# A change to a kernel

A Trainium2 kernel in raw Bass. Each change is traced through the code before it is run; then its result is given, and at the end why.

## The inputs

From the reference program:

~~~python
D_MODEL = 1024
BATCH = 1
SEQ = 256
DEPTH = 1
N_MIXERS = 2
ATT_HEADS = 8
ATT_HEAD_DIM = D_MODEL // ATT_HEADS
MOBA_BLOCK = 256
MOBA_TOPK = 3
MOBA_QUERY_CHUNK = 32
MLSTM_HEADS = 8
MLSTM_DV = D_MODEL // MLSTM_HEADS
MLSTM_DQK = MLSTM_DV // 2
MLSTM_CHUNK = 64
GATE_SOFTCAP = 15.0
D_FF = 4 * D_MODEL
RMS_EPS = 1e-6
N_ATTN_LAYERS = (DEPTH + N_MIXERS - 1) // N_MIXERS
N_MLSTM_LAYERS = DEPTH // N_MIXERS
DEPTH_2 = 2
CHUNK = 64
Q_BLOCK = 128
HEAD_DIM = 64
CONV_WIDTH = D_MODEL // 2
LRU_WIDTH = D_MODEL // 2
CONV_GROUPS = CONV_WIDTH // HEAD_DIM
LRU_HEADS = LRU_WIDTH // HEAD_DIM
SHORT_CONV_K = 3
LRU_CONV_K = 4
RG_C = 8.0
SB_HEADS = D_MODEL // HEAD_DIM
D_FF_2 = ((8 * D_MODEL // 3 + 255) // 256) * 256
N_MOD = 6
EPS = 1e-6
_drawn_inputs = setup_inputs
def setup_inputs(seed=0):
    out = dict(first_inputs(seed))
    for name, value in second_inputs(seed + 1).items():
        if name != "x":
            out[name + "_2"] = value
    return out
def setup_inputs(seed=0):
    import zlib
    import numpy as np
    out = dict(_drawn_inputs(seed))
    spreads = {}
    factors = {'l0_ada_b_2': 2.716,
     'l0_mix_norm_2': 8.0,
     'l0_conv_b_b_2': 64.0,
     'l0_rg_a_w_2': 3.487,
     'l0_rg_a_b_2': 64.0,
     'l0_rg_x_b_2': 64.0,
     'l0_ffn_norm_2': 64.0,
     'l1_ada_b_2': 4.141,
     'l1_mix_norm_2': 64.0,
     'l1_q_norm_2': 64.0,
     'l1_k_norm_2': 64.0,
     'l1_ffn_norm_2': 64.0,
     'l1_w_qkv_2': 2.669,
     'l1_w_out_2': 2.672}
    for name, (base, spread) in spreads.items():
        noise = np.random.default_rng([zlib.crc32(name.encode()), seed]).standard_normal(out[name].shape)
        drawn = base * np.exp(spread * noise) if base else spread * noise
        out[name] = __import__('jax').numpy.asarray(drawn.astype(out[name].dtype))
    for name, factor in factors.items():
        out[name] = (out[name] * factor).astype(out[name].dtype)
    return out
~~~

## The kernel

This version passes the check below. Parts that the changes do not touch are left out, as marked.

~~~python
from contextlib import ExitStack
import concourse.bass as bass
from concourse import mybir
F32 = mybir.dt.float32
F32R = mybir.dt.float32r
ALU = mybir.AluOpType
ACT = mybir.ActivationFunctionType
AX = mybir.AxisListType
P = 128
TOK = 256
NT = TOK // P
D = 1024
KB = D // P
CH = 512
HALF = 256
UNIT = 2048
PART = UNIT // 2
SLOTS = 4
# ... lines 19 to 23 left out
SB_DH = D // SB_HEADS
# ... lines 25 to 29 left out
F_SG = 2816
NJ_MLP = F_MLP // CH
NJ_SG = F_SG // 256
# ... lines 33 to 39 left out
U_QKV2 = U_SG0 + 3 * NJ_SG
U_WOUT1 = U_QKV2 + 12
U_SG1 = U_WOUT1 + 4
U_END = U_SG1 + 3 * NJ_SG
R_CONV_A, R_CONV_B, R_CONV_BIAS, R_RG_A, R_RG_X, R_LAMBDA, N_ROWS = 0, 3, 7, 8, 9, 10, 11
def steps(text):
    return [(s[0], int(s[1:])) for s in text.split()]
ATT_STEPS = steps("""L1 U0 H2 L2 U1 H3 E0 L3 U2 H4 T0 L4 U3 H5 L5 E1 X0 G0 G1 U4 H6 L6 Y0 U5 H7 E2 S0 L7 G2 G3 G4 U6 H8 A0 S1 L8
# ... lines 48 to 55 stand in the diff
    P25 W7 L28 V4 V5 C7 O2 H29 L29 P26 V6 V7 O3 H30 L30 P27 H31 L31 P28 H32 P29 H33 P30""")
# ... lines 57 to 63 stand in the diff
OUT_HI_FIRST = ((0, 1), (1, 1), (0, 0), (1, 0))
def plus(base, i, per):
    return base if i is None else i * per + base
def block_program(nc, a, out):
    ctx = ExitStack()
    with ctx:
        def sb(name, shape, dt=F32):
            return ctx.enter_context(nc.sbuf_tensor(name, shape, dt))
        def ps(name, shape):
            return ctx.enter_context(nc.psum_tensor(name, shape, F32))
        def sem(name):
            return ctx.enter_context(nc.semaphore(name))
# ... lines 76 to 79 left out
        mod = sb("mod", [P, 6 * D])
        gate_ffn = sb("gate_ffn", [P, D])
        x = sb("x", [P, NT, D])
        xn = sb("xn", [P, NT, D])
        aT = sb("aT", [P, 2, KB, TOK], F32R)
        aT_hi, aT_lo = aT[:, 0, :, :], aT[:, 1, :, :]
        hT_hi = sb("hT_hi", [P, 4, TOK], F32R)
        hT_lo = sb("hT_lo", [P, 4, TOK], F32R)
# ... lines 88 to 91 left out
        ones = sb("ones", [P, P])
        neg_dist = sb("neg_dist", [P, SC])
        sb_mask = sb("sb_mask", [P, P])
        cols = sb("cols", [P, LB, 16])
        silu_c = sb("silu_c", [P, KB])
        rg_w = sb("rg_w", [P, 2, LB, P])
        lam = sb("lam", [P, 10, LB])
        sums = sb("sums", [P, 2])
        half_sums = sb("half_sums", [P, 4])
# ... lines 101 to 106 stand in the diff
        qk_rstd = sb("qk_rstd", [P, 16])
        att_max = sb("att_max", [P, 4, 2])
        att_nmax = sb("att_nmax", [P, 4, 2])
        att_sum = sb("att_sum", [P, 4, 2])
        att_rsum = sb("att_rsum", [P, 4, 2])
        tokbuf = scratch[:, 0:2048].rearrange("p (c t n) -> p c t n", c=2, t=NT)
        qkT = scratch[:, 2048:6144].rearrange("p (b n) -> p b n", n=TOK)
        vtok = scratch[:, 6144:8192].rearrange("p (t n) -> p t n", t=NT)
# ... lines 115 to 120 stand in the diff
        probT = ada_flat[:, 0:HEADS * SC].rearrange("p (h n) -> p h n", h=HEADS)
        rows = scratch[0:N_ROWS, 8192:8192 + LRU]
        c_rows = scratch[0:KB, 8192 + LRU:8192 + LRU + P]
        xn_flat = xn[:, :, :].rearrange("p t n -> p (t n)")
        mix_slot = [ada_raw[:, 2, 0:D], ada_raw[:, 2, D:UNIT], xn[:, 0, :], xn[:, 1, :],
                    ada_flat[:, UNIT + D:2 * UNIT], gate_ffn[:, :]]
# ... lines 127 to 146 left out
        acc = ps("acc", [P, 4, CH])
        ub = ps("ub", [P, 2, CH])
# ... lines 149 to 158 left out
        def pair_out(p):
            bank = acc[:, p // 2, :] if p < 4 else ub[:, p // 2 - 2, :]
            return bank[:, (p % 2) * TOK:(p % 2 + 1) * TOK]
        def out_pairs(n):
            b = slice(2 * n, 2 * n + 2)
            if n < 2:
                return acc[:, n, :].rearrange("p (b n) -> p b n", n=TOK), hT_hi[:, b, :], hT_lo[:, b, :]
            return ub[:, n - 2, :].rearrange("p (b n) -> p b n", n=TOK), aT_hi[:, b, :], aT_lo[:, b, :]
# ... lines 167 to 173 stand in the diff
            return banks.rearrange("p a (b n) -> p a b n", n=TOK)
        def blocks_of(banks):
            return banks.rearrange("p a (b n) -> p b a n", n=TOK)
        NORMS_T = 3, 5
        def norm_banks(k, t):
            if k in NORMS_T:
# ... lines 180 to 186 stand in the diff
        rows_loaded = sem("rows_loaded")
        small_loaded = sem("small_loaded")
# ... lines 189 to 193 left out
        w_used = sem("w_used")
        half_done = sem("half_done")
        tile0_done = sem("tile0_done")
        mix_loaded = [sem(f"mix_loaded{n}") for n in range(6)]
        mix_used = sem("mix_used")
        ada_loaded = [sem(f"ada_loaded{n}") for n in range(6)]
        ada_bias = sem("ada_bias")
# ... lines 201 to 206 stand in the diff
        dve_chain = sem("dve_chain")
        act_chain = sem("act_chain")
# ... lines 209 to 212 left out
        sq_done = sem("sq_done")
        sq_half = sem("sq_half")
        var_done = sem("var_done")
        x_half = sem("x_half")
        norm_scaled = sem("norm_scaled")
        rstd_done = sem("rstd_done")
# ... lines 219 to 222 left out
        x_ready = sem("x_ready")
# ... lines 224 to 296 left out
        T0 = {"qkv1": 0, "win": 1, "qkv2": 2}
        SG_U = (U_SG0, U_SG1)
        S0 = {0: 0, 1: NJ_SG - 1}
        def parts_to(u, i=None, per=0):
            return plus(2 * u, i, 2 * per)
# ... lines 302 to 305 left out
        def _(sp):
            def load_part(v, n, src, i, per):
                if v >= SLOTS:
                    sp.wait_ge(lo_done, plus(v - SLOTS + 1, i, 2 * per))
                dst = w_raw[:, v % SLOTS, :].rearrange("p (k n) -> p k n", n=n)
# ... lines 311 to 332 left out
            def load_ada(slot, rb, cols_of, before=None, i=None, per=0):
                if before is not None:
                    sp.wait_ge(ada_used, plus(before, i, per))
                layer, third = cols_of
                src = ada_w[layer][:, bass.ds(rb, 1), third * UNIT:(third + 1) * UNIT]
# ... lines 338 to 455 left out
        def _(pool):
            n_chain = [0]
            def chained(ins):
                n_chain[0] += 1
                ins.then_inc(pool_chain, 1)
                pool.wait_ge(pool_chain, n_chain[0])
            def start_sums(layer, third, dst=None):
                c = slice(third * UNIT, (third + 1) * UNIT)
                dst = mod[:, c] if dst is None else dst
                chained(pool.memset(dst, 0.0))
                pool.dma_start(dst[0:1, :], ada_b[layer][:, c]).then_inc(ada_bias, 16)
            n_rstd = [0]
            def row_rstd(tiles=(0, 1)):
                for t in tiles:
                    n_rstd[0] += 1
                    pool.wait_ge(sq_done, n_rstd[0])
                    chained(pool.tensor_scalar(var[:, t:t + 1], sums[:, t:t + 1], 1.0 / D, EPS, ALU.mult, ALU.add))
                    pool.tensor_tensor(rstd[:, t:t + 1], var[:, t:t + 1], half[:, 0:1], ALU.pow).then_inc(rstd_done, 1)
            n_half = [0]
            def half_var(t, h):
                n_half[0] += 1
                n_rstd[0] += 1
                pool.wait_ge(sq_half, n_half[0])
                pool.tensor_scalar(var[:, t:t + 1], half_sums[:, 2 * t + h:2 * t + h + 1], EPS, None,
                                   ALU.add).then_inc(var_done, 1)
# ... lines 481 to 495 left out
            for lo, n, q0 in ((0, P, 0), (P, TOK, P)):
                part = neg_dist[:, lo:lo + n]
# ... lines 498 to 508 left out
            half_var(1, 0)
            half_var(0, 0)
            half_var(0, 0)
            half_var(1, 1)
            half_var(1, 0)
            row_rstd()
# ... lines 515 to 526 stand in the diff
            def chained(ins):
                n_chain[0] += 1
                ins.then_inc(act_chain, 1)
                act.wait_ge(act_chain, n_chain[0])
            def split_hi(u, i=None, per=0):
                if u >= U_END:
                    return
                for v in range(2 * u, 2 * u + 2):
                    split_part(v, i, per)
            def split_part(v, i=None, per=0):
                act.wait_ge(w_loaded[v % SLOTS], plus(16 * (v // SLOTS + 1), i, 16 * 2 * per // SLOTS))
                if v >= SLOTS:
                    act.wait_ge(w_used, plus(v - SLOTS + 1, i, 2 * per))
                act.activation(w_hi[:, v % SLOTS, :], w_raw[:, v % SLOTS, :], ACT.Copy).then_inc(hi_done, 1)
# ... lines 541 to 543 left out
            n_sq = [0]
            def row_square(t, src):
                n_sq[0] += 1
                act.activation(squares[:, t, :], src, ACT.Square, accum_out=sums[:, t:t + 1]).then_inc(sq_done, 1)
            def half_rstd(t, h, first):
                n_sq[0] += 1
                act.wait_ge(sq_done, n_sq[0])
                act.wait_ge(var_done, first)
# ... lines 552 to 557 stand in the diff
            n_norm = [0]
            def norm(u, layer=None, parts=(0, 0, 0, 0)):
                k = n_norm[0]
                n_norm[0] += 1
                ada_parts(layer, parts[0], parts[1])
                for t in range(NT):
                    act.wait_ge(x_ready, 2 * (k - 1) + t + 1)
                    row_square(t, x[:, t, :])
                    if k == 4:
                        split_part(2 * u + 2 + t)
                    if t == 0 or k == 4:
                        ada_parts(layer, parts[1 + t], parts[2 + t])
                    if t == 0 and k == 4:
                        norm_hi(k, 0)
                if k in (3, 5):
                    norm_hi(k, 0)
                if k in (3, 5):
                    split_hi(u + 1)
                    ada_parts(layer, parts[2], parts[3])
                norm_hi(k, 1)
            def norm_hi(k, t):
                for g in range(2):
                    act.wait_ge(nT_done, 4 * k + 2 * t + g + 1)
                    act.activation(aT_hi[:, 4 * g:4 * g + 4, t * P:(t + 1) * P],
                                   norm_banks(k, t)[g].rearrange("p (b n) -> p b n", n=P), ACT.Copy).then_inc(n_hi, 1)
            def ada_parts(layer, n0, n1):
                for n in range(n0, n1):
                    c = ADA_ORDER[layer][n]
                    if layer and c == 10:
                        act.wait_ge(x_ready, 8)
                    act.wait_ge(ada_sum, 12 * layer + n + 1)
                    dst = mod[:, c * CH:(c + 1) * CH] if c < 10 else gate_ffn[:, (c - 10) * CH:(c - 9) * CH]
                    act.activation(dst, sum_bank(12 * layer + n), ACT.Copy).then_inc(ada_out, 1)
            def copy_chunk(u, bank, ct):
# ... lines 592 to 594 left out
                act.activation(tokbuf[:, ct % 2, 0, :], bank, ACT.Copy).then_inc(chunk_a, 1)
            def copy_features(u, bank, dst, b):
                act.wait_ge(w_used, parts_to(u + 2))
                act.activation(dst[:, b:b + 3:2, :], bank.rearrange("p (b n) -> p b n", n=TOK), ACT.Copy).then_inc(cT_a, 1)
            def copy_T(dst, ct, b, scale=1.0):
                act.wait_ge(cT0, ct + 1)
                act.activation(dst[:, b:b + 2, :], chunk_banks(ct)[:, 0, :].rearrange("p (b n) -> p b n", n=TOK),
                               ACT.Copy, scale=scale).then_inc(cT_a, 1)
            def copy_v(u, n):
                act.wait_ge(w_used, parts_to(u + 2))
                act.activation(vtok[:, 0, n * CH:(n + 1) * CH], acc[:, 2 * n, :], ACT.Copy).then_inc(v_a, 1)
            act.dma_start(gain[0:1, 0, :], gains[0].rearrange("(a n) -> a n", a=1)).then_inc(gain_loaded[0], 16)
            def first_norm(u):
# ... lines 608 to 610 left out
                for t in range(NT):
                    act.wait_ge(x_loaded[t], 16)
                    row_square(t, x[:, t, :])
                    act.wait_ge(sq_done, n_sq[0])
                    chained(act.activation(log_var[:, t:t + 1], sums[:, t:t + 1], ACT.Ln, scale=1.0 / D, bias=eps[:, 0:1]))
                    act.activation(rstd[:, t:t + 1], log_var[:, t:t + 1], ACT.Exp, scale=-0.5).then_inc(rstd_done, 1)
# ... lines 617 to 622 stand in the diff
                elif step == "X":
                    act.wait_ge(cols_T, 1)
                    act.activation(cols[:, :, 0:N_ROWS], ub[:, 0, 0:64].rearrange("p (b r) -> p b r", r=16)[:, :, 0:N_ROWS],
                                   ACT.Copy).then_inc(cols_done, 1)
                    act.activation(silu_c[:, :], ub[:, 0, 64:64 + KB], ACT.Silu).then_inc(cols_done, 1)
# ... lines 628 to 630 left out
                    act.activation(lam[:, 1, :], lam[:, 0, :], ACT.Exp, scale=-1.0).then_inc(lam_exp, 1)
# ... lines 632 to 639 left out
                elif step == "A":
                    act.wait_ge(s_max, n + 1)
                    r = n % 4
                    for t, lo, w in ((0, 0, P), (1, P, TOK)):
                        act.activation(prob[:, r, lo:lo + w], prob[:, r, lo:lo + w], ACT.Exp, scale=DH ** -0.5,
                                       bias=att_nmax[:, r, t:t + 1], accum_out=att_sum[:, r, t:t + 1]).then_inc(s_exp, 1)
# ... lines 646 to 742 left out
            for step, n in LRU_STEPS:
# ... lines 744 to 768 left out
                elif step == "J":
                    act.wait_ge(lru_p, 1)
                    for b in range(LB):
                        last = act.activation(conv_a[:, b, :], uT[:, 4 + b, :], ACT.Copy,
                                              scale=cols[:, b, R_CONV_A + 2:R_CONV_A + 3])
# ... lines 774 to 776 left out
                elif step == "G":
                    dst, row, done = ((gate_r, R_RG_A, lru_r), (gate_i, R_RG_X, lru_i))[n]
# ... lines 779 to 804 left out
            def swiglu(layer):
                u, j0, g0 = SG_U[layer], H0[layer], S0[layer]
                def hi(j, i=None):
                    act.wait_ge(h_ready, plus(j0 + j + 1, i, 2))
                    act.activation(hT_hi[:, hT_blocks(j), :], sg_h, ACT.Copy).then_inc(hT_hi_done, 1)
                def first():
# ... lines 811 to 815 left out
                    act.activation(hT_hi[:, hT_blocks(0), :], blocks_in(acc[:, 0:1, :])[:, 0],
                                   ACT.Copy).then_inc(hT_hi_done, 1)
                def one(v, j, i=None):
# ... lines 819 to 821 left out
                    act.wait_ge(w_used, parts_to(v + 1, i, 6))
                    act.wait_ge(act_h, plus(j0 + j, i, 2))
                    act.activation(sg_gate, ub[:, :, TOK:], ACT.Copy).then_inc(g_rest, 1)
# ... lines 825 to 829 left out
                    act.wait_ge(w_used, parts_to(v + 2, i, 6))
                    act.activation(sg_up, tp[:, :, TOK:], ACT.Copy).then_inc(u_rest, 1)
                    split_part(2 * v + 7, i, 6)
                    hi(j, i)
                    if i is None and j == NJ_SG - 1:
                        return
                    split_part(2 * v + 8, i, 6)
                first()
                one(u + 2, 1)
                with act.Fori(0, (NJ_SG - 3) // 2) as i:
# ... lines 840 to 850 stand in the diff
                elif step == "Q":
                    act.wait_ge(w_used, parts_to(U_QKV2 + 2 * n + 2))
# ... lines 853 to 856 left out
                elif step == "N":
                    act.wait_ge(qk_ss_done, n + 1)
                    chained(act.activation(qk_rstd[:, :], qk_ss[:, :], ACT.Ln, scale=1.0 / SB_DH, bias=eps[:, 0:1]))
                    act.activation(qk_rstd[:, :], qk_rstd[:, :], ACT.Exp, scale=-0.5).then_inc(qk_rstd_done, 1)
# ... lines 861 to 866 left out
                elif step == "G":
# ... lines 868 to 870 left out
                    z = ub[:, :, 0:SC]
                    act.activation(stick_keep.rearrange("p (h n) -> p h n", h=2), z, ACT.Sigmoid,
                                   scale=-SB_DH ** -0.5).then_inc(z_keep, 1)
                    if n >= 2:
# ... lines 875 to 880 stand in the diff
                elif step == "O":
# ... lines 882 to 888 stand in the diff
            n_chain = [0]
            def chained(ins):
                n_chain[0] += 1
                ins.then_inc(dve_chain, 1)
                dve.wait_ge(dve_chain, n_chain[0])
            def split_lo(u, i=None, per=0):
                if u >= U_END:
                    return
                for v in range(2 * u, 2 * u + 2):
                    split_part(v, i, per)
            def split_part(v, i=None, per=0):
                dve.wait_ge(hi_done, hi_count(v, i, per))
                n = v % SLOTS
                dve.tensor_tensor(w_lo[:, n, :], w_raw[:, n, :], w_hi[:, n, :].bitcast(F32),
                                  ALU.subtract).then_inc(lo_done, 1)
# ... lines 904 to 908 left out
            n_norm, n_rstd = [0], [0]
            def norm_scale(t, g):
                chained(dve.tensor_tensor(xn[:, t, :], x[:, t, :], g, ALU.mult))
            def norm_rows(t, g, shift):
                n_rstd[0] += 1
                dve.wait_ge(rstd_done, n_rstd[0])
                src, op, by = (x[:, t, :], ALU.mult, g) if shift is None else (xn[:, t, :], ALU.add, shift)
                for g in range(2):
                    c = slice(g * CH, (g + 1) * CH)
                    dve.scalar_tensor_tensor(xn[:, t, c], src[:, c], rstd[:, t:t + 1], by[:, c], ALU.mult,
                                             op).then_inc(xn_done, 1)
            def norm_lo(t, q):
                k = n_norm[0]
                n_norm[0] += t * q
                dve.wait_ge(n_hi, 4 * k + 2 * t + q + 1)
                part = (slice(None), slice(4 * q, 4 * q + 4), slice(t * P, (t + 1) * P))
                bank_lo(aT_lo[part], aT_hi[part], norm_banks(k, t)[q].rearrange("p (b n) -> p b n", n=P)).then_inc(n_lo, 1)
            half = slice(0, CH), slice(CH, D)
            def scaled(t, h, g):
# ... lines 928 to 932 left out
            def gained(t, h, g):
                c = half[h]
                return dve.tensor_tensor(xn[:, t, c], x[:, t, c], g[:, c], ALU.mult)
# ... lines 936 to 964 left out
            def win_norm(u, g_post, g, shift):
                def residual(t):
# ... lines 967 to 970 left out
                    added(t, 1).then_inc(x_ready, 1)
                    dve.wait_ge(x_half, 3 + t)
                    gained(t, 0, g)
                    dve.wait_ge(x_ready, 3 + t)
                    gained(t, 1, g).then_inc(norm_scaled, 1)
                dve.wait_ge(sq_half, 5)
                scaled(0, 0, g_post)
                dve.wait_ge(sq_done, n_rstd[0] + 1)
                scaled(0, 1, g_post).then_inc(post_scaled, 1)
                residual(0)
                dve.wait_ge(half_done, 2)
                scaled(1, 0, g_post).then_inc(post_scaled, 1)
                dve.wait_ge(norm_scaled, 1)
                norm_rows(0, g, shift)
                dve.wait_ge(sq_half, 7)
                scaled(1, 1, g_post).then_inc(post_scaled, 1)
                norm_lo(0, 0)
                residual(1)
                norm_lo(0, 1)
                dve.wait_ge(norm_scaled, 2)
                norm_rows(1, g, shift)
                split_part(2 * u + 2)
# ... lines 993 to 998 stand in the diff
                part = columns(n)
                chained(dve.tensor_tensor(xn[:, t, part], acc_tile(t)[:, part], g[:, part], ALU.mult))
            def add_gated(t, n=None):
                part = columns(n)
                return dve.tensor_tensor(x[:, t, part], x[:, t, part], xn[:, t, part], ALU.add)
            def gated(t, g, n=None):
                gate(t, g, n)
                return add_gated(t, n)
            def gated_out(n, u_end, g_mod):
                dve.wait_ge(half_done, n)
                gated(0, g_mod, 0).then_inc(x_ready, 1)
                dve.wait_ge(tile0_done, n + 1)
                gated(0, g_mod, 1).then_inc(x_ready, 1)
                dve.wait_ge(half_done, n + 1)
# ... lines 1013 to 1036 stand in the diff
                for t in range(NT):
                    gated(t, g_mod, 0)
                dve.wait_ge(tile0_done, n + 1)
                gated(0, g_mod, 1).then_inc(x_ready, 1)
                dve.wait_ge(x_ready, 2 * n + 1)
                norm_scale(0, g)
                dve.wait_ge(w_used, parts_to(u_end))
                gated(1, g_mod, 1).then_inc(x_ready, 1)
                if out:
                    dve.wait_ge(ada_out, out)
                norm_rows(0, g, shift)
                split_part(2 * u_end + 1)
                dve.wait_ge(x_ready, 2 * n + 2)
                norm_scale(1, g)
                norm_lo(0, 0)
                norm_lo(0, 1)
                norm_rows(1, g, shift)
                split_part(2 * u_end + 2)
                norm_lo(1, 0)
                split_part(2 * u_end + 3)
                norm_lo(1, 1)
            def ada(slot, loads, third, col, before, i=None, per=0, step=0, src=None, dst=None):
                dve.wait_ge(ada_loaded[slot], plus(16 * loads, i, 16 * step))
                if before:
                    dve.wait_ge(ada_used, plus(before, i, per))
                part = mod[:, third * UNIT:(third + 1) * UNIT] if dst is None else dst
                dve.scalar_tensor_tensor(part, ada_slot[slot] if src is None else src, silu_c[:, bass.ds(col, 1)], part,
                                         ALU.mult, ALU.add).then_inc(ada_used, 1)
            def ada_mix(n):
# ... lines 1066 to 1069 left out
                if n >= 2:
                    dve.wait_ge(mix_used, n - 1)
# ... lines 1072 to 1084 stand in the diff
                    dve.wait_ge(cT1, ct - 1)
                dve.tensor_copy(tokbuf[:, ct % 2, 1, :], bank).then_inc(chunk_v, 1)
            def copy_features(u, bank, dst, b):
                dve.wait_ge(w_used, parts_to(u + 2))
                dve.tensor_copy(dst[:, b + 1:b + 4:2, :], bank.rearrange("p (b n) -> p b n", n=TOK)).then_inc(cT_v, 1)
            def copy_T(dst, ct, b, scale=1.0):
                dve.wait_ge(cT1, ct + 1)
                dve.tensor_scalar(dst[:, b + 2:b + 4, :], chunk_banks(ct)[:, 1, :].rearrange("p (b n) -> p b n", n=TOK),
                                  scale, None, ALU.mult).then_inc(cT_v, 1)
            def copy_v(u, n):
                dve.wait_ge(w_used, parts_to(u + 2))
                dve.tensor_copy(vtok[:, 1, n * CH:(n + 1) * CH], acc[:, 2 * n + 1, :]).then_inc(v_v, 1)
            for t in range(NT):
                n_rstd[0] += 1
                dve.wait_ge(rstd_done, n_rstd[0])
# ... lines 1100 to 1238 left out
            def conv_taps(dst, src, row, width):
                for s in range(1, width):
                    if s > 1:
                        chained(ins)
                    for b in range(LB):
                        w = cols[:, b, row + width - 1 - s:row + width - s]
                        ins = dve.scalar_tensor_tensor(dst[:, b, s:], src[:, b, :TOK - s], w, dst[:, b, s:],
# ... lines 1246 to 1304 left out
            def swiglu(layer):
# ... lines 1306 to 1310 left out
                def first():
# ... lines 1312 to 1318 left out
                def one(v, j, i=None, kb=None):
# ... lines 1320 to 1327 left out
                    dve.tensor_tensor(sg_gate, sg_gate, ub[:, :, 0:TOK], ALU.add).then_inc(g_sum, 1)
# ... lines 1329 to 1344 left out
                if layer == 0:
                    ada_gain(1, 1, 16)
                    dve.wait_ge(ada_bias, 96)
                with dve.Fori(0, (NJ_SG - 3) // 2) as i:
# ... lines 1349 to 1359 stand in the diff
                dst = tokbuf[:, (T0["qkv2"] + c) % 2, :, :].rearrange("p t (h d) -> p (t h) d", d=SB_DH)
                dve.wait_ge(qk_rstd_done, c + 1)
                if c >= 2:
                    dve.wait_ge(cT1, T0["qkv2"] + c - 1)
                dve.tensor_tensor(dst, src, qk_rstd[:, :].unsqueeze(2).broadcast_to([P, 16, SB_DH]),
# ... lines 1365 to 1383 left out
            for step, n in STICK_STEPS:
                if step == "L":
                    split_part(2 * U_QKV2 + n)
                elif step == "R":
                    dve.wait_ge(qk_sq_done, n + 1)
                    dve.reduce_sum(qk_ss[:, :], qk_sq, AX.X).then_inc(qk_ss_done, 1)
                elif step == "E":
                    copy_v(U_QKV2 + 2 * n, n - 4)
                elif step == "N":
                    qk_norm(n)
                elif step == "B":
# ... lines 1395 to 1400 stand in the diff
                    stick_weights(n)
                elif step == "O":
                    dve.wait_ge(so_hi, n + 1)
# ... lines 1404 to 1410 stand in the diff
        @block.tensor
        def _(pe):
# ... lines 1413 to 1468 left out
            def down(u, h, i=None, per=0, first=False, lo_count=0, final=False, operand=(hT_hi, hT_lo)):
                if final:
                    for k in range(2):
                        part_ready(2 * u + k, i, per)
                    def hi(t, n, k):
                        down_block(2 * u + k, 2 * h + k, t, n, False, False, lo=False, operand=operand)
                    def lo(t, n, k):
# ... lines 1476 to 1487 left out
                    for n in range(2):
                        for k in range(2):
                            hi(1, n, k)
                            last = lo(1, n, k)
                            if n == 1:
                                last.then_inc(w_used, 1)
                        if n == 0:
                            last.then_inc(half_done, 1)
                    return
                for k in range(2):
# ... lines 1498 to 1508 left out
                    else:
                        for t in range(NT):
                            for n in range(2):
                                last = down_block(v, 2 * h + k, t, n, first and k == 0, False, operand=operand)
                    last.then_inc(w_used, 1)
            n_norm = [0]
# ... lines 1515 to 1521 stand in the diff
                                            ident[:, :])
                    last.then_inc(nT_done, 1)
            def project_T(u, h, banks, i=None, per=0):
                for q in range(2):
# ... lines 1526 to 1535 left out
                    last.then_inc(w_used, 1)
# ... lines 1537 to 1547 left out
            def entry(u, banks, gated=False, ada_parts=0, before_T1=None, tile1_out=0):
# ... lines 1549 to 1686 left out
            ub_banks = ub[:, 0, :], ub[:, 1, :]
            tp_banks = tp[:, 0, :], tp[:, 1, :]
# ... lines 1689 to 1698 stand in the diff
                              stop=True).then_inc(ada_sum, 1)
            pe.wait_ge(consts, 2)
            pe.wait_ge(mix_used, 16)
            ada_sums(0, 0, 3)
            entry(U_MLP, tp_banks, before_T1=lambda: ada_sums(0, 3, 4), tile1_out=1)
            pe.wait_ge(ada_out, 4)
# ... lines 1705 to 1730 left out
            for step, n in LRU_STEPS:
# ... lines 1732 to 1753 left out
                elif step == "T":
                    pe.wait_ge(chunk_a, T0["win"] + 1)
                    pe.wait_ge(chunk_v, T0["win"] + 1)
                    chunk_T(T0["win"], C0["win"])
                elif step == "G":
# ... lines 1759 to 1762 left out
                    for b in range(LB):
                        last = pe.matmul(ub[:, b // 2, (b % 2) * TOK:(b % 2 + 1) * TOK], rg_w[:, n, b, :],
                                         xr[:, b, :], start=True, stop=True)
                    last.then_inc(lru_gate, 1)
            pe.wait_ge(ada_used, 24)
# ... lines 1768 to 1774 stand in the diff
                    if j > 1:
                        pe.wait_ge(g_sum, plus(g0 + j - 1, i, 2))
# ... lines 1777 to 1786 left out
                with pe.Fori(0, (NJ_SG - 3) // 2) as i:
                    for q in range(2):
                        one(2 + q, i)
                one(NJ_SG - 1)
                pe.wait_ge(hT_hi_done, j0 + NJ_SG)
# ... lines 1792 to 1799 stand in the diff
                        f = slice(SB_DH * e, SB_DH * (e + 1))
                        last = pe.matmul(ub[:, e, lo:lo + k.stop], qkT[f, p, q], qkT[f, KB + p, k], start=True, stop=True)
# ... lines 1802 to 1810 left out
            for step, n in STICK_STEPS:
                if step == "P" and n < 24:
                    c = n // 4
# ... lines 1814 to 1819 stand in the diff
                        pe.wait_ge(v_a, 4)
                        pe.wait_ge(v_v, 4)
                    if n in (24, 28):
# ... lines 1823 to 1828 stand in the diff
                elif step == "S":
                    pe.wait_ge(cT_a, C0["qkv2"] + (4 if n >= 4 else 2))
# ... lines 1831 to 1836 stand in the diff
                    if n >= 1:
                        pe.wait_ge(wT_copied, n)
# ... lines 1839 to 1843 left out
                elif step == "V":
                    pe.wait_ge(v_a, 3 if n < 4 else 4)
                    pe.wait_ge(v_v, 3 if n < 4 else 4)
                    pe.wait_ge(wT_copied, n + 1)
# ... lines 1848 to 1854 stand in the diff
    "c_2", "l0_ada_w_2", "l0_ada_b_2", "l0_mix_norm_2", "l0_w_in_2", "l0_conv_a_w_2", "l0_conv_b_w_2",
    "l0_conv_b_b_2", "l0_rg_a_w_2", "l0_rg_a_b_2", "l0_rg_x_w_2", "l0_rg_x_b_2", "l0_rg_lambda_2", "l0_w_out_2",
# ... lines 1857 to 1873 left out
~~~

## The check

Each version is built for the chip and then run in the instruction-level simulator with its race detector on. The run must end, and the outputs must be finite and agree with the reference within bounds. A version can fail by a data race, a semaphore race, a deadlock, NaN or inf, wrong values, a read of memory that it has not written, or a refusal by the build. The simulator fills memory that was never written with NaN and refuses most reads of bytes that still belong to an earlier tile.

## Change 1, to the kernel above

~~~diff
--- before.py
+++ after.py
@@ -48,8 +48,8 @@
     U7 H9 E3 L9 W0 A1 S2 U8 H10 W1 G5 L10 A2 S3 G6 U9 H11 E4 W2 L11 A3 S4 G7 U10 H12 W3 G8 L12 A4 S5 G9
     U11 E5 A5 W4 S6 V0 V1 V2 V3 S7 W5 H13 L13 A6 A7 G10 G11 U12 W6 W7 V4 V5 V6 V7 H14 L14 G12 U13 H15 J30 G13 J31 G14
     G15 U14 H16 L16 U15""")
-STICK_STEPS = steps("""H4 L4 H5 L5 Q0 R0 N0 H6 L6 H7 L7 P4 H8 L8 P5 T0 B0 H9 L9 P6 H10 L10 P7 Q1 R1 N1 H11 L11 P8 H12 L12
-    P9 T1 B1 H13 L13 P10 H14 L14 P11 Q2 R2 N2 H15 L15 P12 H16 L16 P13 T2 B2 H17 L17 P14 H18 L18 P15 Q3 R3 N3 H19
+STICK_STEPS = steps("""H4 L4 H5 L5 Q0 R0 N0 H6 L6 H7 L7 P4 H8 L8 P5 T0 B0 H9 L9 P6 H10 L10 X0 P7 Q1 R1 N1 H11 L11 P8 Y0 H12 L12 I0
+    P9 T1 B1 Z0 H13 L13 P10 H14 L14 P11 Q2 R2 N2 H15 L15 P12 H16 L16 P13 T2 B2 H17 L17 P14 H18 L18 P15 Q3 R3 N3 H19
     P16 S0 M0 L19 G0 H20 A0 P17 T3 S1 M1 H21 D0 L20 G1 A1 P18 W0 S2 M2 D1 B3 H22 C0 G2 L21 A2
     P19 W1 S3 M3 D2 H23 C1 G3 L22 A3 P20 W2 S4 M4 D3 H24 C2 E4 G4 L23 A4 P21 W3 S5 V0 V1 M5 D4 H25 C3 G5 L24 A5 O0
     P22 W4 S6 V2 V3 M6 D5 H26 C4 G6 L25 A6 O1 P23 W5 S7 E5 M7 D6 H27 C5 G7 L26 A7 D7 P24 W6 H28 L27 C6
@@ -57,7 +57,7 @@
 LRU_STEPS = steps("""B6 U0 H2 L2 U1 H3 E0 L3 M6 U2 H4 T0 L4 C0 B7 U3 H5 E1 L5 U4 H6 G0 L6 U5 H7 G1 D0 E2 M7
     L7 U6 H8 L8 D1 U7 H9 L9 Q0 E3 P0 U8 H10 Y0 L10 R0 J0 U9 H11 E4 L11 K0 W0 U10 H12 Z0 L12 Z1
     U11 H13 L13 I0 W1 U12 H14 U13""")
-ADA_ORDER = tuple(range(12)), (0, 1, 2, 3, 4, 5, 8, 9, 6, 7, 10, 11)
+ADA_ORDER = tuple(range(12)), (0, 1, 2, 3, 4, 8, 9, 5, 6, 7, 10, 11)
 QKV_CHUNKS = (0, 2, 1, 3, 4, 5)
 WIN_CHUNKS = (4, 3, 1, 2, 0)
 OUT_LO_FIRST = ((0, 0), (1, 0), (0, 1), (1, 1))
@@ -101,6 +101,7 @@
         var = sb("var", [P, 2])
         log_var = sb("log_var", [P, 2])
         rstd = sb("rstd", [P, 2])
+        ones_r = sb("ones_r", [P, P], F32R)
         half = sb("half", [P, 1])
         eps = sb("eps", [P, 1])
         qk_ss = sb("qk_ss", [P, 16])
@@ -115,6 +116,7 @@
         uT = scratch[:, 2048:7168].rearrange("p (b n) -> p b n", n=TOK)
         prob = scratch[:, 8192:8192 + 4 * SC].rearrange("p (r n) -> p r n", r=4)
         mod_next = ada_raw[:, 1, :]
+        SH_M, G_M, GATE_M, SH_F, G_F, GATE_F = (mod[:, c * D:(c + 1) * D] for c in range(6))
         ada_slot = [ada_raw[:, 0, :], ada_raw[:, 2, :]] + [scratch[:, n * UNIT:(n + 1) * UNIT] for n in range(1, 5)]
         ada_last = scratch[:, 0:UNIT]
         ada_flat = ada_raw[:, :, :].rearrange("p a n -> p (a n)")
@@ -167,7 +169,15 @@
         def sum_bank(m):
             if m < 8:
                 return (tp[:, 1, :] if m < 4 else acc[:, 1, :], ub[:, 0, :], ub[:, 1, :], acc[:, 2, :])[m % 4]
+            if m in (16, 19):
+                return acc[:, 1 if m == 16 else 2, :]
+            if m in (17, 18):
+                return ub[:, m - 17, :]
             return (tp if m < 12 else ub)[:, m % 2, :]
+        def flat(h):
+            return h.rearrange("p b n -> p (b n)")
+        hT_sums = flat(hT_hi[:, :, :]), flat(hT_lo[:, :, :])
+        scale_sums = aT[:, 0, :, P:TOK], aT[:, 1, :, P:TOK]
         def ada_of(j, t):
             return 3 * (j % 2) + t
         def blocks_in(banks):
@@ -180,7 +190,7 @@
                 return [acc[:, 2 * t, :], acc[:, 2 * t + 1, :]]
             if k == 1:
                 return [acc[:, 0, :], acc[:, 1, :]]
-            if k == 2:
+            if k in (2, 4):
                 return [tp[:, 0, :], tp[:, 1, :]]
             return [ub[:, 0, :], ub[:, 1, :]] if t else [tp[:, 0, :], tp[:, 1, :]]
         x_loaded = [sem("x_loaded0"), sem("x_loaded1")]
@@ -201,6 +211,8 @@
         ada_used = sem("ada_used")
         ada_sum = sem("ada_sum")
         ada_out = sem("ada_out")
+        ada_hi = sem("ada_hi")
+        ada_lo = sem("ada_lo")
         ada_gain_done = sem("ada_gain_done")
         consts = sem("consts")
         pool_chain = sem("pool_chain")
@@ -515,12 +527,13 @@
             pool.wait_ge(xn_done, 16)
             start_sums(1, 1)
             start_sums(1, 2)
-            row_rstd()
+            half_var(0, 0)
+            n_rstd[0] += 1
             pool.wait_ge(ada_gain_done, 3)
             chained(pool.memset(stick_new, 0.0))
             for last in (P - 1, SC - 1, SC + P - 1):
                 pool.memset(stick_new[:, last:last + 1], 1.0).then_inc(new_sticks, 1)
-            row_rstd()
+            half_var(0, 0)
         @block.scalar
         def _(act):
             n_chain = [0]
@@ -552,6 +565,21 @@
                 chained(act.activation(log_var[:, t:t + 1], half_sums[:, 2 * t + h:2 * t + h + 1], ACT.Ln,
                                        bias=var[:, t:t + 1]))
                 act.activation(rstd[:, t:t + 1], log_var[:, t:t + 1], ACT.Exp, scale=-0.5).then_inc(rstd_done, 1)
+            def row_root(t):
+                act.wait_ge(sq_done, n_sq[0])
+                chained(act.activation(log_var[:, t:t + 1], sums[:, t:t + 1], ACT.Ln, scale=1.0 / D, bias=eps[:, 0:1]))
+                act.activation(rstd[:, t:t + 1], log_var[:, t:t + 1], ACT.Exp, scale=-0.5).then_inc(rstd_done, 1)
+            def gated_rows(k, t, halves=0, first=0):
+                if t == 1:
+                    act.wait_ge(x_ready, 2 * k)
+                    row_square(1, x[:, 1, :])
+                    row_root(1)
+                    return
+                act.wait_ge(x_half, halves)
+                half_square(0, 0, x[:, 0, 0:CH], sq_half)
+                act.wait_ge(x_ready, 2 * k - 1)
+                half_square(0, 1, x[:, 0, CH:D], sq_done)
+                half_rstd(0, 1, first)
             def half_square(t, h, src, done):
                 act.activation(squares[:, t, h * CH:(h + 1) * CH], src, ACT.Square, scale=D ** -0.5,
                                accum_out=half_sums[:, 2 * t + h:2 * t + h + 1]).then_inc(done, 1)
@@ -617,6 +645,9 @@
                     split_hi(u + t)
                     norm_hi(0, t)
             first_norm(U_QKV1)
+            act.activation(ones_r[:, :], ones[:, :], ACT.Copy)
+            def rounded(dst, src):
+                act.activation(dst[0], src, ACT.Copy).then_inc(ada_hi, 1)
             for step, n in ATT_STEPS:
                 if step == "H":
                     split_hi(U_QKV1 + n)
@@ -840,11 +871,33 @@
                     for q in range(2):
                         one(u + 5 + 3 * q, 2 + q, i)
                 one(u + 3 * NJ_SG - 4, NJ_SG - 1)
-                split_hi(u + 3 * NJ_SG)
+                if layer == 0:
+                    split_part(2 * U_QKV2)
+                    act.preload_act_table_set("natural_log_exp_and_others")
+                    act.wait_ge(ada_used, 40)
+                    rounded(scale_sums, G_F.rearrange("p (b n) -> p b n", n=P))
+                    split_part(2 * U_QKV2 + 1)
+            def qkv_norm(u):
+                n_norm[0] += 1
+                gated_rows(4, 0, 5, 9)
+                split_part(2 * u + 2)
+                norm_hi(4, 0)
+                split_part(2 * u + 3)
+                ada_parts(1, 4, 5)
+                gated_rows(4, 1)
+                norm_hi(4, 1)
+                ada_parts(1, 5, 8)
+            def last_norm(u):
+                n_norm[0] += 1
+                gated_rows(5, 0, 6, 10)
+                norm_hi(5, 0)
+                split_hi(u + 1)
+                gated_rows(5, 1)
+                norm_hi(5, 1)
+                ada_parts(1, 10, 12)
             swiglu(0)
-            norm(U_QKV2, 1, (4, 4, 6, 8))
+            qkv_norm(U_QKV2)
             act.wait_ge(small_loaded, 16 * 8)
-            act.preload_act_table_set("natural_log_exp_and_others")
             for step, n in STICK_STEPS:
                 if step == "H":
                     split_part(2 * U_QKV2 + n)
@@ -875,6 +928,12 @@
                         act.wait_ge(wT_ready, n - 1)
                     act.activation(stick_w[:, n % 2, :].rearrange("p (h n) -> p h n", h=2), z, ACT.Sigmoid,
                                    scale=SB_DH ** -0.5).then_inc(z_beta, 1)
+                    if n == 7:
+                        act.preload_act_table_set("natural_log_exp_and_others")
+                elif step == "X":
+                    rounded(hT_sums, SH_F)
+                elif step == "Z":
+                    ada_parts(1, 8, 10)
                 elif step == "C":
                     act.wait_ge(wT_ready, n + 1)
                     act.activation(stick_wT[:, 2 * n:2 * n + 2, :], tp[:, :, 0:SC], ACT.Copy).then_inc(wT_copied, 1)
@@ -882,7 +941,7 @@
                     act.wait_ge(so_ready, 2 * n + 2)
                     bank, hi, _ = out_pairs(n)
                     act.activation(hi, bank, ACT.Copy).then_inc(so_hi, 1)
-            norm(U_SG1, 1, (8, 8, 10, 12))
+            last_norm(U_SG1)
             swiglu(1)
         @block.vector
         def _(dve):
@@ -993,6 +1052,12 @@
                 norm_lo(1, 0)
                 norm_lo(1, 1)
                 split_part(2 * u + 3)
+            def gated_residual(k, halves, scaled, g):
+                dve.wait_ge(x_half, halves)
+                gained(0, 0, g)
+                dve.wait_ge(x_ready, 2 * k - 1)
+                gained(0, 1, g).then_inc(norm_scaled, 1)
+                dve.wait_ge(norm_scaled, scaled)
             def columns(n):
                 return slice(0, D) if n is None else slice(n * CH, (n + 1) * CH)
             def gate(t, g, n=None):
@@ -1013,24 +1078,44 @@
                 gated(1, g_mod, 0).then_inc(x_ready, 1)
                 dve.wait_ge(w_used, parts_to(u_end))
                 gated(1, g_mod, 1).then_inc(x_ready, 1)
-            def gated_norm(n, u_end, g_mod, g, shift):
-                dve.wait_ge(tile0_done, n + 1)
-                gated(0, g_mod).then_inc(x_ready, 1)
-                dve.wait_ge(x_ready, 2 * n + 1)
-                norm_scale(0, g)
-                dve.wait_ge(w_used, parts_to(u_end))
-                gate(1, g_mod)
-                norm_rows(0, g, shift)
-                add_gated(1).then_inc(x_ready, 1)
-                dve.wait_ge(x_ready, 2 * n + 2)
-                norm_scale(1, g)
+            def qkv_norm(u):
+                dve.wait_ge(half_done, 3)
+                gated(0, gate_ffn, 0).then_inc(x_half, 1)
+                dve.wait_ge(tile0_done, 4)
+                gated(0, gate_ffn, 1).then_inc(x_ready, 1)
+                gated_residual(4, 5, 3, G_M)
+                norm_rows(0, G_M, SH_M)
+                dve.wait_ge(w_used, parts_to(u))
+                gated(1, gate_ffn).then_inc(x_ready, 1)
                 norm_lo(0, 0)
                 norm_lo(0, 1)
-                norm_rows(1, g, shift)
-                split_part(2 * u_end + 2)
+                dve.wait_ge(x_ready, 8)
+                norm_scale(1, G_M)
+                norm_rows(1, G_M, SH_M)
+                split_part(2 * u + 2)
                 norm_lo(1, 0)
                 norm_lo(1, 1)
-                split_part(2 * u_end + 3)
+                split_part(2 * u + 3)
+            def last_norm(u):
+                split_part(2 * u)
+                dve.wait_ge(w_used, parts_to(u - 1))
+                gated(0, GATE_M, 0).then_inc(x_half, 1)
+                split_part(2 * u + 1)
+                dve.wait_ge(tile0_done, 5)
+                gated(0, GATE_M, 1).then_inc(x_ready, 1)
+                gated_residual(5, 6, 4, G_F)
+                norm_rows(0, G_F, SH_F)
+                dve.wait_ge(w_used, parts_to(u))
+                gated(1, GATE_M).then_inc(x_ready, 1)
+                norm_lo(0, 0)
+                norm_lo(0, 1)
+                dve.wait_ge(x_ready, 10)
+                norm_scale(1, G_F)
+                norm_rows(1, G_F, SH_F)
+                split_part(2 * u + 2)
+                norm_lo(1, 0)
+                split_part(2 * u + 3)
+                norm_lo(1, 1)
             def gated_norm_halves(n, u_end, g_mod, g, shift, out):
                 split_part(2 * u_end)
                 dve.wait_ge(w_used, parts_to(u_end - 1))
@@ -1072,13 +1157,17 @@
                 part = mod[:, n % 2 * D:(n % 2 + 1) * D]
                 dve.scalar_tensor_tensor(part, mix_slot[n % 6], silu_c[:, n // 2:n // 2 + 1], part,
                                          ALU.mult, ALU.add).then_inc(mix_used, 1)
+            n_rests = [0]
+            def rounded_rest(dst, src):
+                n_rests[0] += 1
+                dve.wait_ge(ada_hi, n_rests[0])
+                dve.tensor_tensor(dst[1], src, dst[0].bitcast(F32), ALU.subtract).then_inc(ada_lo, 1)
             def ada_gain(layer, c, out):
                 dve.wait_ge(ada_out, out)
                 g = 4 + 2 * layer + (c == 4)
                 dve.wait_ge(gain_loaded[g], 16)
                 part = mod[:, c * D:(c + 1) * D]
                 dve.scalar_tensor_tensor(part, part, 1.0, gain[:, g % 4, :], ALU.add, ALU.mult).then_inc(ada_gain_done, 1)
-            SH_M, G_M, GATE_M, SH_F, G_F = (mod[:, c * D:(c + 1) * D] for c in range(5))
             def copy_chunk(u, bank, ct):
                 dve.wait_ge(w_used, parts_to(u + 2))
                 if ct >= 2:
@@ -1349,11 +1438,13 @@
                     for q in range(2):
                         one(u + 5 + 3 * q, 2 + q, i, kb=q if layer == 0 else None)
                 one(u + 3 * NJ_SG - 4, NJ_SG - 1)
-                split_lo(u + 3 * NJ_SG)
+                if layer == 0:
+                    split_part(2 * U_QKV2)
+                    rounded_rest(scale_sums, G_F.rearrange("p (b n) -> p b n", n=P))
+                    split_part(2 * U_QKV2 + 1)
             swiglu(0)
             dve.wait_ge(ada_gain_done, 3)
-            gated_norm(3, U_QKV2, gate_ffn, G_M, SH_M)
-            ada_gain(1, 4, 20)
+            qkv_norm(U_QKV2)
             dve.wait_ge(small_loaded, 16 * 8)
             def qk_norm(c):
                 src = acc[:, 2 * (c % 2):2 * (c % 2) + 2, :].rearrange("p t (h d) -> p (t h) d", d=SB_DH)
@@ -1395,6 +1486,10 @@
                     copy_T(qkT, T0["qkv2"] + n, 4 * QKV_CHUNKS[n], qk_gain[:, n % 2:n % 2 + 1])
                 elif step == "M":
                     stick_mask(n)
+                elif step == "X":
+                    rounded_rest(hT_sums, SH_F)
+                elif step == "I":
+                    ada_gain(1, 4, 19)
                 elif step == "A":
                     stick_left_of(n)
                 elif step == "D":
@@ -1404,7 +1499,8 @@
                     bank, hi, lo = out_pairs(n)
                     bank_lo(lo, hi, bank).then_inc(so_lo, 1)
             dve.wait_ge(ada_gain_done, 4)
-            gated_norm_halves(4, U_SG1, GATE_M, G_F, SH_F, 22)
+            dve.wait_ge(ada_out, 22)
+            last_norm(U_SG1)
             swiglu(1)
             dve.wait_ge(ada_out, 24)
             gated_out(5, U_END, gate_ffn)
@@ -1515,7 +1611,7 @@
             def norm_T(k, t):
                 for g, bank in enumerate(norm_banks(k, t)):
                     pe.wait_ge(xn_done, 4 * k + 2 * t + g + 1)
-                    if k in (1, 2) and t == 1:
+                    if k in (1, 2, 4) and t == 1:
                         pe.wait_ge(n_lo, 4 * k + g + 1)
                     for b in range(4):
                         last = pe.transpose(bank[:, b * P:(b + 1) * P], xn[:, t, (4 * g + b) * P:(4 * g + b + 1) * P],
@@ -1689,10 +1785,21 @@
             def hidden(u, i, per):
                 for h in range(2):
                     project_T(u + h, h, ub_banks, i, per)
+            def rounded_sums(m, halves, n):
+                pe.wait_ge(ada_lo, n)
+                for i in range(2):
+                    hi, lo = (part[i] for part in halves)
+                    out = sum_bank(m + i) if len(hi.shape) == 2 else blocks_of_bank(sum_bank(m + i), hi.shape[-1])
+                    pe.matmul(out, ones_r[:, :], hi, start=True, stop=False)
+                    pe.matmul(out, ones_r[:, :], lo, start=False, stop=True).then_inc(ada_sum, 1)
+            def blocks_of_bank(bank, n):
+                return bank.rearrange("p (b n) -> p b n", n=n)
+            def hT_halves():
+                return [[part[:, i * CH:(i + 1) * CH] for i in range(2)] for part in hT_sums]
             def ada_sums(layer, n0, n1):
                 for n in range(n0, n1):
                     c, m = ADA_ORDER[layer][n], 12 * layer + n
-                    if m >= 8:
+                    if m >= 8 and m not in (16, 19):
                         pe.wait_ge(ada_out, m - 1)
                     of = mod_next if layer and c < 4 else mod
                     pe.matmul(sum_bank(m), ones[:, :], of[:, c * CH:(c + 1) * CH], start=True,
@@ -1768,7 +1875,7 @@
             ada_sums(1, 0, 4)
             def swiglu(layer):
                 u, j0, g0 = SG_U[layer], H0[layer], S0[layer]
-                entry(u, tp_banks, gated=True)
+                entry(u, tp_banks, gated=True, before_T1=(lambda: ada_sums(1, 11, 12)) if layer else None)
                 pe.wait_ge(ada_out, (16, 24)[layer])
                 def one(j, i=None):
                     v = u + 3 * j - 1
@@ -1792,8 +1899,13 @@
                 down(u + 3 * NJ_SG - 1, (NJ_SG - 1) % 2, lo_count=j0 + NJ_SG, final=True)
             swiglu(0)
             pe.wait_ge(ada_used, 40)
-            ada_sums(1, 4, 8)
-            entry(U_QKV2, (acc[:, 0, :], acc[:, 1, :]), ada_parts=20)
+            pe.wait_ge(x_ready, 7)
+            ada_sums(1, 4, 5)
+            rounded_sums(17, [[part[:, 4 * i:4 * i + 4, :] for i in range(2)] for part in scale_sums], 1)
+            def gate_sum():
+                pe.wait_ge(x_ready, 8)
+                ada_sums(1, 7, 8)
+            entry(U_QKV2, (acc[:, 0, :], acc[:, 1, :]), before_T1=gate_sum, tile1_out=17)
             def pair_scores(p):
                 for q, k, lo in ((slice(0, P), slice(0, P), 0), (slice(P, TOK), slice(0, TOK), P)):
                     for e in range(2):
@@ -1814,6 +1926,8 @@
                     if c >= 2 and n % 4 == 0:
                         pe.wait_ge(cT_a, C0["qkv2"] + c - 1)
                         pe.wait_ge(cT_v, C0["qkv2"] + c - 1)
+                    if n == 4:
+                        pe.wait_ge(ada_out, 20)
                     project(U_QKV2 + n // 2, n // 2 % 2, lambda t: acc[:, 2 * (c % 2) + t, :], parts=(n % 2,))
                 elif step == "P":
                     if n == 24:
@@ -1823,6 +1937,8 @@
                         pe.wait_ge(so_lo, 2 if n == 24 else 4)
                     out_unit(U_WOUT1, OUT_LO_FIRST, n // 2 - 12, (hT_hi, hT_lo) if n < 28 else None,
                              parts=(n % 2,))
+                elif step == "Y":
+                    rounded_sums(20, hT_halves(), 2)
                 elif step == "T":
                     pe.wait_ge(chunk_v, T0["qkv2"] + n + 1)
                     chunk_T(T0["qkv2"] + n, 0)
@@ -1831,6 +1947,8 @@
                     pe.wait_ge(cT_v, C0["qkv2"] + (4 if n >= 4 else 2))
                     if n >= 1:
                         pe.wait_ge(z_beta, n)
+                    else:
+                        pe.wait_ge(ada_out, 22)
                     pair_scores(n).then_inc(z_ready, 1)
                 elif step == "W":
                     pe.wait_ge(z_w, n + 1)
@@ -1848,7 +1966,7 @@
                     if n >= 4:
                         pe.wait_ge(z_beta, 8)
                     pair_weighted(n).then_inc(so_ready, 1)
-            ada_sums(1, 8, 12)
+            ada_sums(1, 10, 11)
             swiglu(1)
 _INPUTS = [
     "x", "norm_mix_pre", "norm_mix_post", "norm_ffn_pre", "norm_ffn_post", "w_up", "w_down", "attn_w_qkv", "attn_w_o",
~~~

### Trace

1. The diff, in order.
- STICK_STEPS: adds X0, Y0, I0, Z0 around P7 to P9.
- ADA_ORDER[1]: c=8,9 become n=5,6; c=5 becomes n=7.
- `ones_r` [P,P] F32R, 512 bytes per partition; module-wide mod slices.
- `sum_bank`: m=16 to acc bank 1, 19 to acc 2, 17/18 to ub 0/1. `hT_sums` aliases hT, `scale_sums` aliases tile 1 of aT.
- `norm_banks`: k=4 uses tp for both tiles. New semaphores ada_hi and ada_lo.
- Pool: two `row_rstd()` become `half_var(0, 0)`.
- ACT: gated_rows, rounded, qkv_norm, last_norm, moved table preloads.
- DVE: matching norms, rounded_rest, later `ada_gain(1, 4, 19)`.
- PE: rounded_sums, moved ada_sums, new entry arguments, waits at P4 and S0.

2. Sum counts. PE issues m=16 (ada_sum 17), rounded 17,18 (to 19; only the second matmul of each pair increments), m=19 (20), rounded 20,21 (22), m=22 (23), m=23 (24). ACT copies n=4, then 5..7, then 8,9, then 10,11, waiting `12 * layer + n + 1` = 17, 18..20, 21..22, 23..24. The orders are identical. n=5,6 select c=8,9 = G_F, matching `scale_sums`; n=8,9 select c=6,7 = SH_F, matching `hT_sums`; n=4 and 7 are the two halves of GATE_M.

3. Consumers. `ada_gain(1, 4, 19)` needs c=8,9, whose copies are ada_out 18 and 19. `dve.wait_ge(ada_out, 22)` precedes last_norm, covering GATE_M (17, 20) and SH_F (21, 22). The gate_ffn copies keep `wait_ge(x_ready, 8)`, so the k=3 gate has been read.

4. Is scale_sums written while aT is still a projection operand? In its last swiglu trip ACT passes `w_used, parts_to(v + 2)`, the up projection; the final down reads hT. ACT then waits ada_used 40, so G_F is complete. DVE subtracts after ada_hi 1. PE reads after ada_lo 1, before tile 1's transposes in entry, and norm_hi(4,1) writes those columns only after nT_done. The in-place overwrite of G_F waits ada_sum 18, which follows ada_lo 1. Closed.

5. hT_sums. X0 on ACT follows `act.wait_ge(x_ready, 8)`, and DVE reached that count only after `w_used, parts_to(u)`, so the final down is over. Y0 reads after ada_lo 2. The next hT writes are O0, behind so_ready, which PE raises after Y0. Shapes: flat hT is [P,1024], halves [P,512]; scale halves are [P,4,128] against a bank viewed as [P,4,128]. All are F32R from SBUF on both matmul sides, one bank each, with start on hi and stop on lo. The pair does not interleave with another group in its bank.

6. Banks. m=16 overwrites acc 1 after `pe.wait_ge(x_ready, 7)`, when both tile-0 gates have read acc 0 and 1. m=19 overwrites acc 2 after x_ready 8. Entry projects into acc 0 and 1; `tile1_out=17` names the copy that empties acc 1. The body of entry is left out; the MLP call's `tile1_out=1`, with m=0 in tp 1, fits a wait before tile 1's projection. P4 has c=1 and writes acc 2 and 3: `pe.wait_ge(ada_out, 20)` protects the m=19 sum.

7. ub. m=20,21 follow P4's ada_out 20, so m=17,18 have been copied. S0 waits ada_out 22 before scores. Could T1, between Y0 and Z0 in the list, overwrite the sums? The definition of chunk_banks is left out. T3 runs between S0 and S1 with scores in ub, which suggests that these transposes do not use ub, but does not prove it. For m=22, P28 has waited so_lo 4, so ub output pairs are evacuated. m=23 waits ada_out 22 and uses ub 1; PE waits ada_out 24 after entry.

8. k=4 in tp. Tile 1's transposes overwrite tile 0's banks. PE waits `n_lo, 4 * k + g + 1`, 17 for g=0 and 18 for g=1; norm_lo(0,g) itself waits n_hi, so both readers are finished. DVE reaches those norm_lo calls before norm_rows(1), so no cycle arises.

9. Half-row statistics. win_norm used x_half 3 and 4, so 5 and 6 are next. It used sq_half 5 and 7, and the visible Pool list ending (0,0),(0,0),(1,1),(1,0) matches numbers 5 to 8; first=9 and 10 fit. Pool adds EPS to half_sums[0], ACT waits var_done and takes Ln of half_sums[1] plus var[0]: the mean square plus EPS, scaled by D^-0.5 inside Square. Tile 1 uses row_root with scale 1/D. Each tile raises rstd_done once, and norm_scaled 3, 4 follow 1, 2. The squares and var reuse are ordered by sq_half and ACT's chained Ln.

10. DVE gating. half_done rises twice per final down: win_norm uses 2, qkv_norm 3, and the last gated_out 5 and 6. `tile0_done` 4 and 5 equal the old n+1. gained(0,0) waits x_half for its own add; gained(0,1) waits x_ready 7 or 9. Every norm_rows in qkv_norm and last_norm waits norm_scaled or follows a chained norm_scale. Splits on both engines run through parts 0,1,2,3 and then H4/L4; last_norm takes DVE parts 32 to 35 after L31. No part is lost or doubled.

11. Cycles. X0, Y0, Z0 and I0 occur in one shared list: ACT rounds, DVE subtracts, PE sums, ACT copies. gate_sum waits x_ready 8, which needs the final down and tile 0's rstd, neither behind that sum. I0 needs only ada_out 19 and `gain_loaded[7]`.

12. Pool's removed row_rstd let the stick_new memset start earlier, after half_var number 9. It still waits ada_gain_done 3, and sq_half 9 follows DVE's whole swiglu. What stick_new aliases is left out, so its other neighbours cannot be checked.

13. `ones_r` is copied from Pool's `ones` right after first_norm. No new wait is printed; first_norm needs eps from Pool, and its opening lines are left out. PE's `wait_ge(consts, 2)` before ada_sums raises the question whether ACT has waited for the same count. If it had not waited for a count that covers Pool's write of `ones`, this could be an unordered read. The printed lines do not settle it. PE's later read of ones_r is behind ada_hi and ada_lo; the Trainium skill's VectorE and ScalarE queue rule (strict FIFO) puts the copy ahead of the rounding on ACT.

14. Tables: Ln/Exp norms and the stick sigmoids are unaffected in value by a preload. Precision: 1.0 is exact and hi plus lo restores nearly all fp32 bits, so the gains remain accurate.

15. Weighing. No fault follows from printed lines. The riskiest new access is the aT tile-1 reuse, closed by ada_hi/ada_lo before entry. Residual risk is a data race on `ones` or an unseen alias. The forecast is a pass.

Verdict before the run: it passes the check (chance of passing: 73 in 100).

### Result

The version passed the check. It also gave the right result on a Trainium2 chip.

## Why change 1 passed

A near version deadlocked:

~~~text
DeadlockException: Deadlock detected!
simulate(): machine quiescent with 18 timeline(s) still parked — deadlock:
  core 0 I-1871: parked on SemWait { wait: SyncWait { sync_type: semaphore, id: 157, ant_name: Some("nT_done"), wait_mode: sem_ge_imm, wait_value: Some(19), wait_reg: None }, receive_overhead_ns: 8 }
  core 0 I-3319: parked on SemWait { wait: SyncWait { sync_type: semaphore, id: 158, ant_name: Some("n_hi"), wait_mode: sem_ge_imm, wait_value: Some(19), wait_reg: None }, receive_overhead_ns: 7 }
[cut]
~~~

From that version to this one:

~~~diff
--- before.py
+++ after.py
@@ -1800,5 +1800,5 @@
                 for n in range(n0, n1):
                     c, m = ADA_ORDER[layer][n], 12 * layer + n
-                    if m >= 8:
+                    if m >= 8 and m not in (16, 19):
                         pe.wait_ge(ada_out, m - 1)
                     of = mod_next if layer and c < 4 else mod
@@ -1899,8 +1899,8 @@
                 down(u + 3 * NJ_SG - 1, (NJ_SG - 1) % 2, lo_count=j0 + NJ_SG, final=True)
             swiglu(0)
-            rounded_sums(17, [[part[:, 4 * i:4 * i + 4, :] for i in range(2)] for part in scale_sums], 1)
             pe.wait_ge(ada_used, 40)
             pe.wait_ge(x_ready, 7)
             ada_sums(1, 4, 5)
+            rounded_sums(17, [[part[:, 4 * i:4 * i + 4, :] for i in range(2)] for part in scale_sums], 1)
             def gate_sum():
                 pe.wait_ge(x_ready, 8)
~~~

The easiest place to break is the sum m = 19 that `gate_sum` issues inside `entry`, named by `before_T1`. The line that keeps it safe is `if m >= 8 and m not in (16, 19):`.

The near version has `if m >= 8:`, so m = 19 waits for `ada_out` 18, the copy of n = 5. ACT makes that copy in `ada_parts(1, 5, 8)`, after `norm_hi(4, 1)`. That call first waits for `nT_done` at 4*4 + 2*1 + 0 + 1 = 19. PE raises 19 only with tile 1's transposes, which `before_T1`, by its name, places behind the sum; the body of `entry` is left out. PE, ACT and PE again close the cycle.

The message agrees: the wait on `nT_done` 19 is likely ACT in `norm_hi(4, 1)`. The wait on `n_hi` 19 is likely DVE in `norm_lo(1, 0)`, a victim behind it. PE's own wait is in the cut part or not shown. The rule comes from the code: a queue may not wait for something that its own later instruction enables.

The move of `rounded_sums(17, ...)` is no part of this cycle. It repairs the order of the counts: in the near version m = 17 raises `ada_sum` 17, the count on which ACT copies n = 4 from bank acc 1, before m = 16 has been issued.

Without that wait, bank acc 2 is still guarded: `pe.wait_ge(x_ready, 8)` comes first, after DVE's gate of tile 1. The copy of n = 7 is awaited by `pe.wait_ge(ada_out, 20)` before P4 writes acc 2 again. For m = 16 the dropped wait was for `ada_out` 15, and `pe.wait_ge(x_ready, 7)` remains.

The trace in hindsight. The forecast was right. Steps 2, 6 and 8 carried the order of sums, the bank guards and the reuse of tp, and their counts hold.

Step 11 dismissed cycles too briefly. It showed that `x_ready` 8 does not depend on the sum, but did not test the `ada_out` condition, and step 1 omitted that changed line. The near version deadlocked just there.

Steps 6, 7, 9, 12 and 13 leaned on left-out lines: `entry`, `chunk_banks`, Pool's earlier calls, the alias of `stick_new` and the wait before `ones` is read. The simulator run shows no race or unwritten read there in that run. The chip run shows only a right result. Step 14's accuracy claim has no printed source, but the values passed.

To carry over. When a sum is moved in front of a transpose through a callback such as `before_T1`, follow each of its waits to the engine that meets it, and check that this engine is not first waiting for that same transpose.
